# Gate projection of the merge phase moved into the last mixer trip, with early evacuation of the first unit's logits

A Trainium2 kernel in raw Bass, reviewed for correctness before it was run.

## The reference

~~~python
import math
import jax, jax.numpy as jnp
from jax import lax
import numpy as np
D_MODEL = 1024
BATCH = 1
SEQ = 512
DEPTH = 1
CHUNK = 64
D_SSM = D_MODEL // 2
SSM_GROUP = 16
N_GROUPS = D_SSM // SSM_GROUP
STATE = 64
N_HEADS = 8
HEAD_DIM = 64
D_ATTN = N_HEADS * HEAD_DIM
D_IN = D_SSM + 3 * D_ATTN
D_FF = 4 * D_MODEL
Q_BLOCK = 128
EPS = 1e-6
DT_MIN = 1e-3
DT_MAX = 1e-1
def rmsnorm(x, g):
    xf = x.astype(jnp.float32)
    y = xf * lax.rsqrt(jnp.mean(xf * xf, axis=-1, keepdims=True) + EPS)
    return (y * g.astype(jnp.float32)).astype(x.dtype)
def s5_branch(u, A_re, A_im, log_dt, B_re, B_im, C_re, C_im, D_skip, w_glu, b_glu):
    f32 = jnp.float32
    bsz, seq, _ = u.shape
    uf = u.astype(f32)
    ug = uf.reshape(bsz, seq, N_GROUPS, SSM_GROUP)
    lam = lax.complex(A_re.astype(f32), A_im.astype(f32))
    dt = jnp.exp(log_dt.astype(f32))[:, None]
    a_bar = jnp.exp(lam * dt)
    b_bar = ((a_bar - 1.0) / lam)[..., None] * lax.complex(B_re.astype(f32), B_im.astype(f32))
    bu = lax.complex(jnp.einsum('bsgc,gpc->bsgp', ug, b_bar.real),
                     jnp.einsum('bsgc,gpc->bsgp', ug, b_bar.imag))
    a = jnp.broadcast_to(a_bar, (1, seq, N_GROUPS, STATE))
    def combine(left, right):
        a_l, b_l = left
        a_r, b_r = right
        return a_r * a_l, a_r * b_l + b_r
    _, states = lax.associative_scan(combine, (a, bu), axis=1)
    y = (jnp.einsum('bsgp,gcp->bsgc', states.real, C_re.astype(f32))
         - jnp.einsum('bsgp,gcp->bsgc', states.imag, C_im.astype(f32)))
    y = y.reshape(bsz, seq, D_SSM) + D_skip.astype(f32) * uf
    y = jax.nn.gelu(y)
    y = y * jax.nn.sigmoid(y @ w_glu.astype(f32) + b_glu.astype(f32))
    return y.astype(u.dtype)
def stick_breaking_attention(q, k, v):
    f32 = jnp.float32
    bsz, seq, nh, dh = q.shape
    nb = seq // Q_BLOCK
    qb = q.astype(f32).reshape(bsz, nb, Q_BLOCK, nh, dh).transpose(1, 0, 2, 3, 4)
    kf = k.astype(f32)
    vf = v.astype(f32)
    key_pos = jnp.arange(seq)
    scale = HEAD_DIM ** -0.5
    def one_block(args):
        blk, q_blk = args
        q_pos = blk * Q_BLOCK + jnp.arange(Q_BLOCK)
        z = jnp.einsum('bqhd,bkhd->bhqk', q_blk, kf) * scale
        mask = key_pos[None, :] < q_pos[:, None]
        log_fail = jnp.where(mask, jax.nn.log_sigmoid(-z), 0.0)
        after = lax.cumsum(log_fail, axis=3, reverse=True) - log_fail
        log_w = jax.nn.log_sigmoid(z) + after
        w = jnp.where(mask, jnp.exp(log_w), 0.0)
        return jnp.einsum('bhqk,bkhd->bqhd', w, vf)
    out = lax.map(one_block, (jnp.arange(nb), qb))
    return out.transpose(1, 0, 2, 3, 4).reshape(bsz, seq, nh * dh).astype(q.dtype)
def first_inputs(seed: int = 0) -> dict:
    key = jax.random.key(seed)
    ks = jax.random.split(key, 22)
    f32 = jnp.float32
    def nrm(k, shape, scale):
        return jax.random.normal(k, shape, f32) * scale
    x = nrm(ks[0], (BATCH, SEQ, D_MODEL), 1.0)
    norm_mix = 1.0 + nrm(ks[1], (DEPTH, D_MODEL), 0.02)
    w_in = nrm(ks[2], (DEPTH, D_MODEL, D_IN), D_MODEL ** -0.5)
    A_re = -0.5 + nrm(ks[3], (DEPTH, N_GROUPS, STATE), 0.01)
    A_im = jnp.pi * jnp.arange(STATE, dtype=f32) + nrm(ks[4], (DEPTH, N_GROUPS, STATE), 0.01)
    log_dt = jax.random.uniform(ks[5], (DEPTH, N_GROUPS), f32, math.log(DT_MIN), math.log(DT_MAX))
    B_re = nrm(ks[6], (DEPTH, N_GROUPS, STATE, SSM_GROUP), (2 * SSM_GROUP) ** -0.5)
    B_im = nrm(ks[7], (DEPTH, N_GROUPS, STATE, SSM_GROUP), (2 * SSM_GROUP) ** -0.5)
    C_re = nrm(ks[8], (DEPTH, N_GROUPS, SSM_GROUP, STATE), STATE ** -0.5)
    C_im = nrm(ks[9], (DEPTH, N_GROUPS, SSM_GROUP, STATE), STATE ** -0.5)
    D_skip = nrm(ks[10], (DEPTH, D_SSM), 1.0)
    w_glu = nrm(ks[11], (DEPTH, D_SSM, D_SSM), D_SSM ** -0.5)
    b_glu = nrm(ks[12], (DEPTH, D_SSM), 0.02)
    w_up_ssm = nrm(ks[13], (DEPTH, D_SSM, D_MODEL), D_SSM ** -0.5)
    w_up_attn = nrm(ks[14], (DEPTH, D_ATTN, D_MODEL), D_ATTN ** -0.5)
    w_gate = nrm(ks[15], (DEPTH, D_MODEL, 2 * D_MODEL), D_MODEL ** -0.5)
    b_gate = nrm(ks[16], (DEPTH, 2 * D_MODEL), 0.02)
    w_out = nrm(ks[17], (DEPTH, D_MODEL, D_MODEL), D_MODEL ** -0.5)
    norm_mlp = 1.0 + nrm(ks[18], (DEPTH, D_MODEL), 0.02)
    w_ff1 = nrm(ks[19], (DEPTH, D_MODEL, D_FF), D_MODEL ** -0.5)
    w_ff2 = nrm(ks[20], (DEPTH, D_FF, D_MODEL), D_FF ** -0.5)
    norm_final = 1.0 + nrm(ks[21], (D_MODEL,), 0.02)
    return {"x": x, "norm_mix": norm_mix, "w_in": w_in, "A_re": A_re, "A_im": A_im,
            "log_dt": log_dt, "B_re": B_re, "B_im": B_im, "C_re": C_re, "C_im": C_im,
            "D_skip": D_skip, "w_glu": w_glu, "b_glu": b_glu, "w_up_ssm": w_up_ssm,
            "w_up_attn": w_up_attn, "w_gate": w_gate, "b_gate": b_gate, "w_out": w_out,
            "norm_mlp": norm_mlp, "w_ff1": w_ff1, "w_ff2": w_ff2, "norm_final": norm_final}
def first_block(x, norm_mix, w_in, A_re, A_im, log_dt, B_re, B_im, C_re, C_im, D_skip, w_glu, b_glu,
              w_up_ssm, w_up_attn, w_gate, b_gate, w_out, norm_mlp, w_ff1, w_ff2, norm_final):
    h = x
    bsz, seq, _ = x.shape
    for l in range(DEPTH):
        u = rmsnorm(h, norm_mix[l])
        proj = u @ w_in[l]
        u_ssm, q, k, v = jnp.split(proj, [D_SSM, D_SSM + D_ATTN, D_SSM + 2 * D_ATTN], axis=-1)
        y_ssm = s5_branch(u_ssm, A_re[l], A_im[l], log_dt[l], B_re[l], B_im[l], C_re[l], C_im[l],
                          D_skip[l], w_glu[l], b_glu[l])
        y_attn = stick_breaking_attention(q.reshape(bsz, seq, N_HEADS, HEAD_DIM),
                                          k.reshape(bsz, seq, N_HEADS, HEAD_DIM),
                                          v.reshape(bsz, seq, N_HEADS, HEAD_DIM))
        gates = jax.nn.sigmoid((u @ w_gate[l] + b_gate[l]).astype(jnp.float32)).astype(u.dtype)
        g_ssm, g_attn = jnp.split(gates, 2, axis=-1)
        merged = g_ssm * (y_ssm @ w_up_ssm[l]) + g_attn * (y_attn @ w_up_attn[l])
        h = h + merged @ w_out[l]
        hid = jax.nn.relu(rmsnorm(h, norm_mlp[l]) @ w_ff1[l])
        h = h + (hid * hid) @ w_ff2[l]
    return rmsnorm(h, norm_final)
DEPTH_2 = 2
PLE_DIM = 256
N_MIXERS = 2
GLA_HEADS = 4
GLA_KEY_DIM = D_MODEL // 2
GLA_VAL_DIM = D_MODEL
GLA_DK = GLA_KEY_DIM // GLA_HEADS
GLA_DV = GLA_VAL_DIM // GLA_HEADS
GLA_GATE_RANK = 16
GLA_GATE_NORMALIZER = 16.0
GLA_CHUNK = 64
GLA_IN = 2 * GLA_KEY_DIM + 2 * GLA_VAL_DIM + GLA_GATE_RANK
FOX_HEADS = 16
FOX_WIDTH = D_MODEL
FOX_HD = FOX_WIDTH // FOX_HEADS
FOX_BLOCK = 128
FOX_IN = 4 * FOX_WIDTH + FOX_HEADS
N_GLA = (DEPTH_2 + 1) // 2
N_FOX = DEPTH_2 // 2
def rms_norm(x, g):
    xf = x.astype(jnp.float32)
    y = xf * lax.rsqrt(jnp.mean(xf * xf, axis=-1, keepdims=True) + EPS)
    return (y * g.astype(jnp.float32)).astype(x.dtype)
def to_heads(t, n_heads):
    b, s, w = t.shape
    return t.reshape(b, s, n_heads, w // n_heads).transpose(0, 2, 1, 3)
def gla_chunked(q, k, v, log_a):
    b_, h_, s_, dk = q.shape
    dv = v.shape[-1]
    n = s_ // GLA_CHUNK
    q = q.reshape(b_, h_, n, GLA_CHUNK, dk)
    k = k.reshape(b_, h_, n, GLA_CHUNK, dk)
    v = v.reshape(b_, h_, n, GLA_CHUNK, dv)
    cum = jnp.cumsum(log_a.reshape(b_, h_, n, GLA_CHUNK, dk), axis=3)
    q_in = q * jnp.exp(cum)
    k_in = k * jnp.exp(-cum)
    causal = jnp.tril(jnp.ones((GLA_CHUNK, GLA_CHUNK), dtype=bool))
    attn = jnp.where(causal, jnp.einsum('bhncd,bhnjd->bhncj', q_in, k_in), 0.0)
    o_intra = jnp.einsum('bhncj,bhnjv->bhncv', attn, v)
    cum_last = cum[:, :, :, -1:, :]
    k_dec = k * jnp.exp(cum_last - cum)
    decay_chunk = jnp.exp(cum_last[:, :, :, 0, :])
    def step(state, inp):
        k_n, v_n, d_n = inp
        new_state = state * d_n[..., None] + jnp.einsum('bhcd,bhcv->bhdv', k_n, v_n)
        return new_state, state
    xs = (jnp.moveaxis(k_dec, 2, 0), jnp.moveaxis(v, 2, 0), jnp.moveaxis(decay_chunk, 2, 0))
    init = jnp.zeros((b_, h_, dk, dv), jnp.float32)
    _, states = lax.scan(step, init, xs)
    o_inter = jnp.einsum('bhncd,nbhdv->bhncv', q_in, states)
    return (o_intra + o_inter).reshape(b_, h_, s_, dv)
def gla_mixer(h, w_in, w_a2, b_a, o_gain, w_out):
    b_, s_, _ = h.shape
    proj = h @ w_in
    q, k, v, g, a_lr = jnp.split(
        proj, [GLA_KEY_DIM, 2 * GLA_KEY_DIM, 2 * GLA_KEY_DIM + GLA_VAL_DIM, 2 * GLA_KEY_DIM + 2 * GLA_VAL_DIM], axis=-1)
    log_a = jax.nn.log_sigmoid((a_lr @ w_a2).astype(jnp.float32) + b_a.astype(jnp.float32)) / GLA_GATE_NORMALIZER
    qh = to_heads(q, GLA_HEADS).astype(jnp.float32) * (GLA_DK ** -0.5)
    kh = to_heads(k, GLA_HEADS).astype(jnp.float32)
    vh = to_heads(v, GLA_HEADS).astype(jnp.float32)
    ah = to_heads(log_a, GLA_HEADS)
    o = gla_chunked(qh, kh, vh, ah).astype(h.dtype)
    o = rms_norm(o.transpose(0, 2, 1, 3), o_gain).reshape(b_, s_, GLA_VAL_DIM)
    return (o * jax.nn.silu(g)) @ w_out
def fox_attention(q, k, v, log_f):
    b_, h_, s_, d = q.shape
    nq = s_ // FOX_BLOCK
    c = jnp.cumsum(log_f, axis=-1)
    q_blocks = jnp.moveaxis(q.reshape(b_, h_, nq, FOX_BLOCK, d), 2, 0)
    c_blocks = jnp.moveaxis(c.reshape(b_, h_, nq, FOX_BLOCK), 2, 0)
    starts = jnp.arange(nq, dtype=jnp.int32) * FOX_BLOCK
    key_pos = jnp.arange(s_, dtype=jnp.int32)
    scale = FOX_HD ** -0.5
    def block(args):
        qb, cb, start = args
        q_pos = start + jnp.arange(FOX_BLOCK, dtype=jnp.int32)
        logits = (jnp.einsum('bhqd,bhkd->bhqk', qb, k).astype(jnp.float32) * scale
                  + cb[..., :, None] - c[..., None, :])
        mask = key_pos[None, :] <= q_pos[:, None]
        probs = jax.nn.softmax(jnp.where(mask, logits, -jnp.inf), axis=-1)
        return jnp.einsum('bhqk,bhkd->bhqd', probs.astype(v.dtype), v)
    out = lax.map(block, (q_blocks, c_blocks, starts))
    return jnp.moveaxis(out, 0, 2).reshape(b_, h_, s_, d)
def fox_mixer(h, w_in, b_f, q_gain, k_gain, w_out):
    b_, s_, _ = h.shape
    proj = h @ w_in
    q, k, v, g, f_logit = jnp.split(proj, [FOX_WIDTH, 2 * FOX_WIDTH, 3 * FOX_WIDTH, 4 * FOX_WIDTH], axis=-1)
    log_f = jax.nn.log_sigmoid(f_logit.astype(jnp.float32) + b_f.astype(jnp.float32))
    qh = rms_norm(to_heads(q, FOX_HEADS), q_gain)
    kh = rms_norm(to_heads(k, FOX_HEADS), k_gain)
    vh = to_heads(v, FOX_HEADS)
    o = fox_attention(qh, kh, vh, log_f.transpose(0, 2, 1))
    o = o.transpose(0, 2, 1, 3).reshape(b_, s_, FOX_WIDTH)
    return (o * jax.nn.silu(g)) @ w_out
def second_inputs(seed: int = 0) -> dict:
    key = jax.random.key(seed)
    ks = jax.random.split(key, 20)
    f32 = jnp.float32
    nrm = lambda k, shape, fan_in: jax.random.normal(k, shape, f32) * (fan_in ** -0.5)
    gain = lambda k, shape: 1.0 + 0.02 * jax.random.normal(k, shape, f32)
    return {
        "x": jax.random.normal(ks[0], (BATCH, SEQ, D_MODEL), f32),
        "p": jax.random.normal(ks[1], (DEPTH_2, BATCH, SEQ, PLE_DIM), f32),
        "norm_mixer": gain(ks[2], (DEPTH_2, D_MODEL)),
        "gla_w_in": nrm(ks[3], (N_GLA, D_MODEL, GLA_IN), D_MODEL),
        "gla_w_a2": nrm(ks[4], (N_GLA, GLA_GATE_RANK, GLA_KEY_DIM), GLA_GATE_RANK),
        "gla_b_a": 0.1 * jax.random.normal(ks[5], (N_GLA, GLA_KEY_DIM), f32),
        "gla_o_norm": gain(ks[6], (N_GLA, GLA_DV)),
        "gla_w_out": nrm(ks[7], (N_GLA, GLA_VAL_DIM, D_MODEL), GLA_VAL_DIM),
        "fox_w_in": nrm(ks[8], (N_FOX, D_MODEL, FOX_IN), D_MODEL),
        "fox_b_f": 2.0 + 0.5 * jax.random.normal(ks[9], (N_FOX, FOX_HEADS), f32),
        "fox_q_norm": gain(ks[10], (N_FOX, FOX_HD)),
        "fox_k_norm": gain(ks[11], (N_FOX, FOX_HD)),
        "fox_w_out": nrm(ks[12], (N_FOX, FOX_WIDTH, D_MODEL), FOX_WIDTH),
        "ple_proj": nrm(ks[13], (DEPTH_2, PLE_DIM, D_MODEL), PLE_DIM),
        "ple_gate": nrm(ks[14], (DEPTH_2, D_MODEL, D_MODEL), D_MODEL),
        "ple_norm": gain(ks[15], (DEPTH_2, D_MODEL)),
        "final_norm": gain(ks[16], (D_MODEL,)),
    }
def second_block(x, p, norm_mixer, gla_w_in, gla_w_a2, gla_b_a, gla_o_norm, gla_w_out,
              fox_w_in, fox_b_f, fox_q_norm, fox_k_norm, fox_w_out,
              ple_proj, ple_gate, ple_norm, final_norm):
    h = x
    for i in range(DEPTH_2):
        hn = rms_norm(h, norm_mixer[i])
        j = i // N_MIXERS
        if i % N_MIXERS == 0:
            h = h + gla_mixer(hn, gla_w_in[j], gla_w_a2[j], gla_b_a[j], gla_o_norm[j], gla_w_out[j])
        else:
            h = h + fox_mixer(hn, fox_w_in[j], fox_b_f[j], fox_q_norm[j], fox_k_norm[j], fox_w_out[j])
        h = h + (p[i] @ ple_proj[i]) * jax.nn.sigmoid(rms_norm(h, ple_norm[i]) @ ple_gate[i])
    return rms_norm(h, final_norm)
def setup_inputs(seed=0):
    out = dict(first_inputs(seed))
    for name, value in second_inputs(seed + 1).items():
        if name != "x":
            out[name + "_2"] = value
    return out
def reference(
    x, norm_mix, w_in, A_re, A_im, log_dt, B_re, B_im, C_re, C_im, D_skip, w_glu, b_glu,
    w_up_ssm, w_up_attn, w_gate, b_gate, w_out, norm_mlp, w_ff1, w_ff2, norm_final, p_2,
    norm_mixer_2, gla_w_in_2, gla_w_a2_2, gla_b_a_2, gla_o_norm_2, gla_w_out_2, fox_w_in_2,
    fox_b_f_2, fox_q_norm_2, fox_k_norm_2, fox_w_out_2, ple_proj_2, ple_gate_2, ple_norm_2,
    final_norm_2,
):
    x = first_block(
        x, norm_mix, w_in, A_re, A_im, log_dt, B_re, B_im, C_re, C_im, D_skip, w_glu, b_glu,
        w_up_ssm, w_up_attn, w_gate, b_gate, w_out, norm_mlp, w_ff1, w_ff2, norm_final,
    )
    return second_block(
        x, p_2, norm_mixer_2, gla_w_in_2, gla_w_a2_2, gla_b_a_2, gla_o_norm_2, gla_w_out_2,
        fox_w_in_2, fox_b_f_2, fox_q_norm_2, fox_k_norm_2, fox_w_out_2, ple_proj_2, ple_gate_2,
        ple_norm_2, final_norm_2,
    )
_drawn_inputs = setup_inputs
def setup_inputs(seed=0):
    import zlib
    import numpy as np
    out = dict(_drawn_inputs(seed))
    spreads = {}
    factors = {'norm_mix': 4.43,
     'A_re': 200.0,
     'A_im': 2.676,
     'log_dt': 2.805,
     'B_re': 3.722,
     'B_im': 3.753,
     'C_re': 3.796,
     'C_im': 3.806,
     'b_glu': 8.0,
     'b_gate': 8.0,
     'norm_mlp': 2.819,
     'norm_mixer_2': 2.876,
     'gla_o_norm_2': 5.788,
     'fox_q_norm_2': 8.0,
     'fox_k_norm_2': 8.0,
     'ple_norm_2': 200.0,
     'final_norm_2': 20.519}
    for name, (base, spread) in spreads.items():
        noise = np.random.default_rng([zlib.crc32(name.encode()), seed]).standard_normal(out[name].shape)
        drawn = base * np.exp(spread * noise) if base else spread * noise
        out[name] = __import__('jax').numpy.asarray(drawn.astype(out[name].dtype))
    for name, factor in factors.items():
        out[name] = (out[name] * factor).astype(out[name].dtype)
    return out
~~~

## The kernel before

This version passed the check below.

Parts that the change does not touch are left out, as marked.

~~~python
from contextlib import ExitStack
import concourse.bass as bass
import concourse.mybir as mybir
import numpy as np
F32 = mybir.dt.float32
F32R = mybir.dt.float32r
U32 = mybir.dt.uint32
I32 = mybir.dt.int32
ALU = mybir.AluOpType
ACT = mybir.ActivationFunctionType
AX = mybir.AxisListType
P = 128
T = 512
D = 1024
DC = D // P
TT = T // P
DH = 512
HC = DH // P
FFB = 8
S5_PAIRS = 16
GLA_H = 4
GLA_N = 8
GLA_C = 64
FOX_PAIRS = 8
EPS = 1e-6
NEG = -1e30
ROUND = 12582912.0
TWO_PI = float(np.nextafter(np.float32(2 * np.pi), np.float32(0)))
UW = 2048
U_MIX, N_MIX = 0, 8
U_MERGE = U_MIX + N_MIX
MERGE_BLOCKS = [2, 2, 4, 2, 2, 4, 4, 2, 2, 2, 2, 4, 4]
U_OUT = U_MERGE + len(MERGE_BLOCKS)
U_FF = U_OUT + 4
U_ALR = U_FF + 4 * FFB
U_GLA = U_ALR + 1
U_GLAG = U_GLA + 2 * GLA_H
U_GLAO = U_GLAG + 4
U_PLE0 = U_GLAO + 4
U_F = U_PLE0 + 5
U_FOX = U_F + 1
U_FOXO = U_FOX + 2 * FOX_PAIRS
U_PLE1 = U_FOXO + 4
NU = U_PLE1 + 5
BLOCKS = ([2] * N_MIX + MERGE_BLOCKS + [2] * 4 + [2, 2, 4, 4] * FFB + [1] + [2] * (2 * GLA_H + 8)
          + [8, 2, 2, 2, 2] + [1] + [2] * (2 * FOX_PAIRS + 4) + [8, 2, 2, 2, 2])
DONE = [0]
for _b in BLOCKS:
    DONE.append(DONE[-1] + _b)
assert len(BLOCKS) == NU
VEC = {}
# ... lines 52 to 58 left out
NVEC = _at
CST = {}
# ... lines 61 to 65 left out
NCST = _at
KB_AT = {0: 0, 1: 512, 3: 896, 2: 1024}
QB_AT = {3: 0, 2: 512, 0: 896, 1: 1024}
NZ = 1280
QB_GROUPS = ((3,), (2, 0), (1,))
QB_COL = {3: 0, 2: 1, 0: 2, 1: 3}
# ... lines 72 to 85 left out
def build(nc, wstream, xT, pT, vecs_d, cst_d, s5p_d, cpad_d, wa2_d, outT):
    ctx = ExitStack()
    with ctx:
        def sb(name, shape, dt=F32, stack=ctx):
            return stack.enter_context(nc.sbuf_tensor(name, shape, dt))
        def sem(name):
            return ctx.enter_context(nc.semaphore(name))
# ... lines 93 to 120 left out
        with scope() as m:
            ys = sb("ys", [P, HC, T], F32, m)
            ya = sb("ya", [P, HC, T], F32, m)
            with scope() as e:
                tvec = sb("tvec", [P, T], F32, e)
                s5p = sb("s5p", [P, 24, S5_PAIRS], F32, e)
                BT = sb("BT", [P, HC, 2, P], F32, e)
# ... lines 128 to 161 left out
            with scope() as s:
# ... lines 163 to 165 left out
                alo = sb("alo", [P, HC, T], F32R, s)
                gate = sb("gate", [P, 2, 4, T], F32, s)
                glu = sb("glu", [P, 2, T], F32, s)
                mg = glu
# ... lines 170 to 228 left out
        ps = ctx.enter_context(nc.psum_tensor("ps", [P, 8, 512], F32))
        flat = ps[:, :, :].rearrange("p b n -> p (b n)")
        SS_BANK = (7, 4, 7, 7, 7, 7, 7)
        RMS_BANK2 = 3
        H_BASE = (None, 0, 64, 72, 80, 88, 96)
        BOTH = 2
        N_CST = 10
        X_PARTS = 4
        KV_FIRST = (0, 1, 4)
# ... lines 238 to 245 left out
        hi_done, lo_done = sem("weights_hi_done"), sem("weights_lo_done")
        block_done = sem("block_done")
        act_own, dve_own, pool_own = sem("act_own_steps"), sem("dve_own_steps"), sem("pool_own_steps")
        consts_ready, bias_ready = sem("consts_ready"), sem("bias_ready")
        sq_done, acc_done, ss_done = sem("norm_squares"), sem("norm_chunk_sums"), sem("norm_sums")
        sq2_done, acc2_done = sem("norm2_squares"), sem("norm2_chunk_sums")
        rs_done, bc_done, un_done, u_hi, u_ready = sem("norm_rms"), sem("norm_rms_spread"), sem("norm_scaled"), sem("norm_hi"), sem("u_ready")
        gss_done, fln_done, fy_done = sem("gla_sums"), sem("fox_norm_log"), sem("fox_norm_guess")
        h_added = sem("h_added")
        h_normed = sem("h_normed")
        s5_exp, s5_arg, s5_trig = sem("s5_exp"), sem("s5_arg"), sem("s5_trig")
        B_ready, BT_done = sem("s5_B_scaled"), sem("s5_B_transposed")
        bs_ready, nim_ready = sem("s5_B_staged"), sem("s5_C_ready")
        q_hi, qk_ready, vT_ready, uch_ready = sem("qk_hi"), sem("qk_ready"), sem("vT_ready"), sem("u_ssm_ready")
        v_tr, v_hi, v_ready = sem("v_transposed"), sem("v_hi"), sem("v_ready")
        phase_ready, table_ready = sem("s5_phase"), sem("s5_tables")
        bu_done, bu_used, z5_done, z5_used, rot_out, y5_done, ys_done = (sem("s5_" + n) for n in (
            "bu", "bu_used", "state", "state_used", "rotated", "y", "chunk"))
        z_done, l_done, sp_done, l_hi, l_ready, tri_done = (sem("att_" + n) for n in (
            "scores", "log1p", "softplus", "fail_hi", "fail_ready", "logw"))
        w_hi, w_ready, pv_done, ya_done = sem("att_w_hi"), sem("att_w_ready"), sem("att_out"), sem("att_stored")
        ye_hi, y_ready, sig_evac, y2_mult, up_evac, mg_done, mg_hi, mg_ready = (sem("merge_" + n) for n in (
            "hi", "branch_ready", "sigmoid", "glu", "up", "sum", "sum_hi", "sum_ready"))
        rl_done, hd_done, hd_hi, hd_ready = sem("relu_done"), sem("hid_done"), sem("hid_hi"), sem("hid_ready")
        alr_ready, la_mm, la_abs, la_ln, cum_done = (sem("gla_" + n) for n in (
            "lowrank", "gate_logits", "gate_evac", "gate_log", "cum"))
        dec_in, dec_done, in_done, in_hi, in_ready = (sem("gla_" + n) for n in (
            "decay_in", "decays", "scaled", "scaled_hi", "scaled_ready"))
        kd_tr, kd_hi, kd_ready, gv_hi, gv_ready = (sem("gla_" + n) for n in (
            "k_transposed", "k_hi", "k_ready", "v_hi", "v_ready"))
        ai_mm, ai_done, ai_hi, ai_ready = (sem("gla_" + n) for n in ("attn", "attn_masked", "attn_hi", "attn_ready"))
        kv_mm, st_done, st_hi, st_ready = (sem("gla_" + n) for n in ("kv", "state", "state_hi", "state_ready"))
        go_mm, otm_done, ot_done, go_done = (sem("gla_" + n) for n in (
            "out", "out_normed", "out_transposed", "stored"))
        g_evac, prod_done, gated, gated_hi = (sem("gate_" + n) for n in ("silu", "product", "u", "u_hi"))
        fox_silu = sem("fox_silu")
        f_evac, f_ln_done, f_min, c_ready, f_exp = (sem("fox_" + n) for n in ("f_in", "f_log", "f_min", "c_ready", "f_one"))
        qk_copy, qk_sq, qk_ss, qk_n, fq_hi, fq_ready = (sem("fox_" + n) for n in (
            "qk", "squares", "sums", "qk_normed", "qk_hi", "qk_ready"))
        fvT_ready, g_copy, fv_tr, fv_hi, fv_ready = (sem("fox_" + n) for n in ("vT", "g", "v_transposed", "v_hi", "v_ready"))
        cm_ready, fz_done, max_done, exp_done, p_done, pt_done, pt_hi, pt_ready, fpv_done, fo_done = (
            sem("fox_" + n) for n in ("bias", "scores", "max", "exp", "probs", "transposed", "probs_hi", "probs_ready",
                                      "pv", "stored"))
        pe_hi, pe_ready, pp_done, sg_done = sem("ple_hi"), sem("ple_ready"), sem("ple_proj"), sem("ple_sigmoid")
        sgp = sem("ple_gated")
        out_ready = sem("out_ready")
        def norm_chunk_sum(waits, eng, j, c):
            waits.wait_ge(sq_done, DC * j + c + 1)
            if c >= 2:
                waits.wait_ge(acc_done, (DC - 1) * j + c - 1)
            eng.tensor_tensor(acc[:, :], sq[:, 0, :] if c == 1 else acc[:, :], sq[:, c % 2, :], ALU.add).then_inc(acc_done, 1)
        def norm_chunk_sums(waits, eng, j):
            for c in range(1, DC - 1):
                norm_chunk_sum(waits, eng, j, c)
        block = ctx.enter_context(nc.Block())
        @block.sync
        def _(sp):
            sp.dma_start(s5p[:, 0:3, :], s5p_d[:, 0:48].rearrange("p (a b) -> p a b", a=3)).then_inc(par_in, 16)
            a, b = CST["ones"]
            sp.dma_start(ones[:, :], cst_d[:, a:b]).then_inc(first_in, 16)
            for k in range(X_PARTS):
                c = slice(k * DC // X_PARTS, (k + 1) * DC // X_PARTS)
                sp.dma_start(h[:, c, :], xT[:, c, :]).then_inc(x_in[k], 16)
            sp.dma_start(vecs[:, :], vecs_d).then_inc(first_in, 16)
            a, b = CST["ident"]
            sp.dma_start(ident[:, :], cst_d[:, a:b]).then_inc(first_in, 16)
            for n in range(2):
                sp.dma_start(wraw[:, n, :], wstream[n]).then_inc(landed[n], 16)
            sp.dma_start(s5b[:, 0:2, :], s5p_d[:, 48:].rearrange("p (a b) -> p a b", a=2)).then_inc(B_in, 16)
# ... lines 315 to 395 left out
        def _(pe):
# ... lines 397 to 402 left out
            def gemm(n, slot, blocks, cols, hi, lo, by_k=False, k_wait=None, part=None):
# ... lines 404 to 406 left out
                def step(b, k):
                    col, w0, kc, x0, bank = b
                    three(ps[:, bank, :], wh[:, w0 + k, col:col + P], wl[:, w0 + k, col:col + P],
                          hi[:, x0 + k, :], lo[:, x0 + k, :], k == 0, k == kc - 1,
                          block_done if k == kc - 1 else None)
                if by_k:
                    for k in range(blocks[0][2]):
# ... lines 414 to 427 left out
            def gemm_part(n, k, b):
# ... lines 429 to 431 left out
                three(ps[:, b, :], wh[:, k, cols], wl[:, k, cols], uhi[:, k, :], ulo[:, k, :], k == 0, k == DC - 1,
                      block_done if k == DC - 1 else None)
            def two(bank):
                return [(0, 0, DC, 0, bank), (P, 0, DC, 0, bank + 1)]
            def one(k):
                return [(k * P, 0, DC, 0, k)]
            def u_wait(j):
# ... lines 439 to 471 left out
            def mixer(i, last=False):
# ... lines 473 to 503 left out
                                mm = nc.tensor.matmul(zf[:, at:at + n], lhs[:, :], part[:, KB_AT[kc]:KB_AT[kc] + n],
                                                      start=False, stop=False, skip_group_check=True)
                    mm.then_inc(tri_done, 1)
                def weigh_values(hh):
                    pe.wait_ge(w_ready, i * 2 + (hh + 1))
                    for kb in range(TT):
                        n = T - kb * P
                        three(ps[:, Z0, kb * P:], vhi[:, kb, :], vlo[:, kb, :], athi[:, KB_AT[kb]:KB_AT[kb] + n],
                              atlo[:, KB_AT[kb]:KB_AT[kb] + n], kb == 0, kb == TT - 1,
                              pv_done if kb == TT - 1 else None)
                def y(p):
                    pe.wait_ge(rot_out, i * 4 + (p + 1))
                    pe.wait_ge(nim_ready, i + 1)
                    nc.tensor.matmul(ps[:, YB, :], Cs[:, p, 0, :], rout1[:, 0, :], start=(p == 0), stop=False)
                    mm = nc.tensor.matmul(ps[:, YB, :], Cn[:, p, :], rout1[:, 1, :], start=False, stop=(p == 3))
                    mm.then_inc(y5_done, 1)
                scores(0)
                bu(0)
                pe.wait_ge(v_ready, i + 1)
                gemm(i * 2 + 2, 0, one(0), 256, uhi, ulo)
                bu(1)
                gemm(i * 2 + 2, 0, one(1), 256, uhi, ulo, part=range(DC // 2))
                log_weights(0)
                y(0)
                bu(2)
                weigh_values(0)
                scores(1)
                gemm(i * 2 + 2, 0, one(1), 256, uhi, ulo, part=range(DC // 2, DC // 2 + 1))
                y(1)
                bu(3)
                gemm(i * 2 + 2, 0, one(1), 256, uhi, ulo, part=range(DC // 2 + 1, DC))
                if not last:
                    pe.wait_ge(qk_ready, i * 2 + 3)
                    gemm(i * 2 + 3, 1, one(0), 256, uhi, ulo)
                log_weights(1)
                y(2)
                if not last:
                    pe.wait_ge(qk_ready, i * 2 + 4)
                    gemm(i * 2 + 3, 1, one(1), 256, uhi, ulo)
                    transpose_values(i + 1)
                weigh_values(1)
                y(3)
                pe.wait_ge(ya_done, i * 2 + 2)
            def merge():
                n = U_MERGE
                pe.wait_ge(ya_done, 2 * HC)
                gemm(n + 1, (n + 1) % 2, two(2), 256, uhi, ulo)
                pe.wait_ge(ys_done, HC)
                pe.wait_ge(y_ready, HC)
                gemm(n + 2, (n + 2) % 2, [(m * P, 0, HC, 0, 4 + m) for m in range(4)], 512, yhi, ylo)
                pe.wait_ge(sig_evac, 2)
                gemm(n + 3, (n + 3) % 2, two(0), 256, uhi, ulo)
                pe.wait_ge(sig_evac, 4)
                gemm(n + 4, (n + 4) % 2, two(2), 256, uhi, ulo)
                def up(k, bank):
                    blocks = [(0, 0, HC, 0, bank), (P, 0, HC, 0, bank + 1)]
                    pe.wait_ge(lo_done, k + 1)
                    gemm_up(k, blocks, bank)
                def gemm_up(k, blocks, bank):
                    slot = k % 2
                    wh = whi[:, slot, :].rearrange("p (k c) -> p k c", c=256)
                    wl = wlo[:, slot, :].rearrange("p (k c) -> p k c", c=256)
                    for m in range(2):
                        for b, (xh, xl) in enumerate(((yhi, ylo), (ahi, alo))):
                            for kk in range(HC):
                                w = b * HC + kk
                                three(ps[:, bank + 2 * m + b, :], wh[:, w, m * P:(m + 1) * P], wl[:, w, m * P:(m + 1) * P],
                                      xh[:, kk, :], xl[:, kk, :], kk == 0, kk == HC - 1,
                                      block_done if kk == HC - 1 else None)
                pe.wait_ge(y_ready, 3 * HC)
                pe.wait_ge(sig_evac, 12)
                up(n + 5, 0)
                up(n + 6, 4)
                pe.wait_ge(up_evac, 4)
                gemm(n + 7, (n + 7) % 2, two(0), 256, uhi, ulo)
                gemm(n + 8, (n + 8) % 2, two(2), 256, uhi, ulo)
                pe.wait_ge(sig_evac, 14)
                gemm(n + 9, (n + 9) % 2, two(0), 256, uhi, ulo)
                pe.wait_ge(sig_evac, 16)
                gemm(n + 10, (n + 10) % 2, two(2), 256, uhi, ulo)
                pe.wait_ge(up_evac, 8)
                up(n + 11, 4)
                pe.wait_ge(sig_evac, 20)
                up(n + 12, 0)
                n = U_OUT
                pe.wait_ge(up_evac, 12)
                gemm(n, n % 2, two(4), 256, mhi, mlo, True, lambda k: pe.wait_ge(mg_ready, k + 1))
                gemm(n + 1, (n + 1) % 2, two(6), 256, mhi, mlo)
                pe.wait_ge(up_evac, 16)
                gemm(n + 2, (n + 2) % 2, two(0), 256, mhi, mlo)
                gemm(n + 3, (n + 3) % 2, two(2), 256, mhi, mlo)
            ADDED_FF = DC
            def ff(i):
                for q in range(2):
# ... lines 598 to 603 left out
                    pe.wait_ge(h_added, at - 4)
                    gemm(n, s, two(a), 256, uhi, ulo, True, first)
                    gemm(n + 1, 1 - s, two(a + 2), 256, uhi, ulo)
                    pe.wait_ge(h_added, at)
                    gemm(n + 2, s, [(m * P, 0, 4, 0, b + m) for m in range(4)], 512, hdhi, hdlo, True,
# ... lines 609 to 618 left out
            def gla_values(i):
# ... lines 620 to 624 left out
                for t in range(TT):
                    tok = slice(t * P, (t + 1) * P)
                    for k in range(DC):
                        three(ps[:, 2 + t // 2, (t % 2) * 256:(t % 2) * 256 + 256], uhi[:, k, tok], ulo[:, k, tok],
                              wh[:, k, :], wl[:, k, :], k == 0, k == DC - 1,
                              block_done if k == DC - 1 and t % 2 else None)
            def gla_head(i, last=False):
                pe.wait_ge(in_done, i * 3 + 3)
# ... lines 633 to 640 left out
                n = i * 2 + (U_GLA + 2)
                gemm(n, U_GLA % 2, one(0), 256, uhi, ulo, part=range(3))
                pe.wait_ge(kd_ready, i + 1)
                pe.wait_ge(gv_ready, i + 1)
                for c in range(GLA_N - 1):
                    rows = slice(64 * (c % 2), 64 * (c % 2) + 64)
                    keys = slice((c // 2) * P, (c // 2 + 1) * P)
                    three(kv_sums(c), kdhi[rows, keys], kdlo[rows, keys], gvhi[rows, c // 2, :], gvlo[rows, c // 2, :],
                          True, True, kv_mm)
                gemm(n, U_GLA % 2, one(0), 256, uhi, ulo, part=range(3, DC))
                gemm(n, U_GLA % 2, one(1), 256, uhi, ulo)
                pe.wait_ge(ai_ready, i + 1)
                pe.wait_ge(st_done, i * (GLA_N - 1) + (GLA_N - 1))
# ... lines 654 to 665 left out
                else:
                    gemm(U_GLAG + 1, (U_GLAG + 1) % 2, two(2), 256, uhi, ulo)
                pe.wait_ge(otm_done, i + 1)
                for dv in range(2):
# ... lines 670 to 672 left out
            def residual_gemm(n, added, k_wait):
                for b in range(4):
                    if b >= 2:
                        pe.wait_ge(h_added, added + 2 * (b - 1))
                    gemm(n + b, (n + b) % 2, two(2 * (b % 2)), 256, uhi, ulo, b == 0, k_wait if b == 0 else None)
            def gate_gemm(n):
                for b in range(2, 4):
                    pe.wait_ge(g_evac, 2 * (b - 1))
                    gemm(n + b, (n + b) % 2, two(2 * (b % 2)), 256, uhi, ulo)
            def ple_proj(layer, n, j):
                pe.wait_ge(pe_ready, 2 * layer + 2)
# ... lines 684 to 686 left out
                for m in range(DC):
# ... lines 688 to 693 left out
                    for k in range(2):
                        three(ps[:, 4 + m % 3, :], wh[:, k, m * P:(m + 1) * P], wl[:, k, m * P:(m + 1) * P], pehi[:, k, :],
                              pelo[:, k, :], k == 0, k == 1, block_done if k == 1 else None)
            def ple_gate(layer, n, j):
                for b in range(4):
                    if b >= 2:
                        pe.wait_ge(sg_done, 8 * layer + 2 * (b - 1))
                    gemm(n + b, (n + b) % 2, two(2 * (b % 2)), 256, uhi, ulo, b == 0, u_wait(j) if b == 0 else None)
            TB = 5
            tf = flat[:, TB * 512:TB * 512 + NZ]
# ... lines 704 to 713 left out
            def fox(i, last=False):
# ... lines 715 to 752 left out
                if not last:
                    gemm(i * 2 + (U_FOX + 2), U_FOX % 2, one(0), 256, uhi, ulo)
                transpose_probs(0)
                scores(1)
                if not last:
                    pe.wait_ge(g_copy, i + 1)
                    gemm(i * 2 + (U_FOX + 2), U_FOX % 2, one(1), 256, uhi, ulo)
                weigh_values(0)
                transpose_probs(1)
                if not last:
                    fox_qk_sums(i + 1)
                    pe.wait_ge(qk_copy, i * 2 + 4)
                    gemm(i * 2 + (U_FOX + 3), (U_FOX + 1) % 2, one(0), 256, uhi, ulo)
                weigh_values(1)
                if not last:
                    fox_transpose_values(i + 1)
                    gemm(i * 2 + (U_FOX + 3), (U_FOX + 1) % 2, one(1), 256, uhi, ulo)
            pe.wait_ge(first_in, 48)
            norm_sums(0)
            norm_spread(0)
            gemm(0, 0, two(0), 256, uhi, ulo, True, u_wait(0))
            pe.wait_ge(qk_ready, 2)
            gemm(1, 1, one(0), 256, uhi, ulo)
            s5_prepare()
            gemm(1, 1, one(1), 256, uhi, ulo)
            transpose_values(0)
            pe.wait_ge(consts_ready, 6)
# ... lines 780 to 810 left out
            pe.wait_ge(qk_copy, 2)
            gemm(U_FOX + 1, (U_FOX + 1) % 2, two(0), 256, uhi, ulo)
            fox_transpose_values(0)
            with nc.tensor.Fori(0, FOX_PAIRS - 1) as i:
# ... lines 815 to 822 left out
        def _(act):
            own = Chain(act, act_own)
            A = nc.scalar.activation
            def copy(out, in_, scale=1.0):
                return A(out, in_, ACT.Copy, scale=scale)
            def split_hi(n, slot, parity_turn, done_before=None):
                act.wait_ge(landed[slot], parity_turn * 16 + 16)
                if done_before is not None:
                    act.wait_ge(block_done, done_before)
                copy(whi[:, slot, :], wraw[:, slot, :]).then_inc(hi_done, 1)
            def split_static(n):
                if n < NU:
                    split_hi(n, n % 2, n // 2, DONE[n - 1] if n >= 2 else None)
            def square(j, c):
                if j == 0:
# ... lines 838 to 872 left out
            def evac_qk(i):
                act.wait_ge(block_done, i * 4 + 2)
                copy(qkhi[:, 0, :], ps[:, 0, :], 0.125).then_inc(q_hi, 1)
                copy(qkhi[:, 1, :], ps[:, 1, :]).then_inc(q_hi, 1)
            def evac_v(i):
                act.wait_ge(block_done, i * 4 + 3)
                copy(vT[:, :], ps[:, 0, :]).then_inc(vT_ready, 1)
            def values_hi(i):
                act.wait_ge(v_tr, i + 1)
                copy(vhi[:, :, :], ps[:, 0, :].rearrange("p (t c) -> p t c", t=TT)).then_inc(v_hi, 1)
            def evac_u(i):
                act.wait_ge(block_done, i * 4 + 4)
                copy(uch[:, :], ps[:, 1, :]).then_inc(uch_ready, 1)
            def table(i, p):
# ... lines 887 to 892 left out
            def mixer(i, last=False):
                def log1p(hh):
                    act.wait_ge(z_done, i * 2 + (hh + 1))
                    own.do(A(att[:, :], zf, ACT.Abs))
                    own.sync()
                    own.do(A(att[:, :], att[:, :], ACT.Exp, scale=-1.0))
                    own.sync()
                    A(att[:, :], att[:, :], ACT.Ln, bias=one_b).then_inc(l_done, 1)
                def fail_hi(hh):
                    act.wait_ge(sp_done, i * 2 + (hh + 1))
                    copy(athi[:, :], att[:, :]).then_inc(l_hi, 1)
                def weights(hh):
                    act.wait_ge(tri_done, i * 2 + (hh + 1))
                    own.do(A(att[:, :], zf, ACT.Exp))
                    own.sync()
                    copy(athi[:, :], att[:, :]).then_inc(w_hi, 1)
                def load_exp():
                    own.sync()
                    own.do(A(biases[:, 6:7], zero_b, ACT.Exp))
                def store(hh):
                    act.wait_ge(pv_done, i * 2 + (hh + 1))
                    rows = slice(64 * hh, 64 * hh + 64)
                    copy(ya[rows, i, :], ps[rows, Z0, :]).then_inc(ya_done, 1)
                log1p(0)
                split_hi(None, 1, i + 1, i * 4 + 4)
                fail_hi(0)
                weights(0)
                table(i, 2)
                store(0)
                table(i, 3)
                load_exp()
                log1p(1)
                if not last:
                    evac_qk(i + 1)
                fail_hi(1)
                if not last:
                    split_hi(None, 0, i + 2, i * 4 + 6)
                weights(1)
                if not last:
                    evac_v(i + 1)
                    table(i + 1, 0)
                store(1)
                if not last:
                    values_hi(i + 1)
                    table(i + 1, 1)
                    act.wait_ge(ys_done, i + 1)
                    evac_u(i + 1)
                    act.wait_ge(bu_done, i * 4 + 4)
                    copy(Bs[:, :, :], BT[:, i + 1, :, :]).then_inc(bs_ready, 1)
            def merge():
                n = U_MERGE
                for c in range(HC):
                    act.wait_ge(ys_done, c + 1)
                    own.do(A(ys[:, c, :], ys[:, c, :], ACT.Gelu_apprx_tanh))
                own.sync()
                for c in range(HC):
                    copy(yhi[:, c, :], ys[:, c, :]).then_inc(ye_hi, 1)
                act.wait_ge(ya_done, 2 * HC)
                for c in range(HC):
                    copy(ahi[:, c, :], ya[:, c, :]).then_inc(ye_hi, 1)
                def gates(unit, branch, m):
                    for b in range(2):
                        act.wait_ge(block_done, DONE[unit] + b + 1)
                        A(gate[:, branch, m % 4 + b, :], ps[:, 2 * branch + b, :], ACT.Sigmoid,
                          bias=vec("b_gate", DC * branch + m + b)).then_inc(sig_evac, 1)
                    split_static(unit + 2)
                gates(n, 0, 0)
                gates(n + 1, 1, 0)
                for m in range(4):
                    act.wait_ge(block_done, DONE[n + 2] + m + 1)
                    if m >= 2:
                        act.wait_ge(y2_mult, m - 1)
                    A(glu[:, m % 2, :], ps[:, 4 + m, :], ACT.Sigmoid, bias=vec("b_glu", m)).then_inc(sig_evac, 1)
                split_static(n + 4)
                for m in range(HC):
                    act.wait_ge(y2_mult, m + 1)
                    copy(yhi[:, m, :], ys[:, m, :]).then_inc(ye_hi, 1)
                gates(n + 3, 0, 2)
                gates(n + 4, 1, 2)
                def sums_hi(unit, m0):
                    for m in range(m0, m0 + 2):
                        act.wait_ge(mg_done, m + 1)
                        copy(mhi[:, m, :], mg[:, m % 2, :]).then_inc(mg_hi, 1)
                    split_static(unit + 2)
                sums_hi(n + 5, 0)
                sums_hi(n + 6, 2)
                for k in range(4):
                    gates(n + 7 + k, k % 2, 4 + 2 * (k // 2))
                sums_hi(n + 11, 4)
                sums_hi(n + 12, 6)
                split_squares(U_OUT, 1)
            def split_squares(n, j, between=None):
                for k in range(4):
                    if k < 3:
                        split_static(n + 2 + k)
                    if k == 1 and between is not None:
                        between()
# ... lines 990 to 992 left out
            def ff(i, last=False):
                for q in range(2):
                    n = U_FF + 4 * q
                    turn = i * 4
                    base = i * 24 + (DONE[U_FF] + 12 * q)
                    a = 4 * q
                    hid = i * 8 + 4 * q
                    def relu(m):
                        act.wait_ge(block_done, base + (m + 1))
                        A(rl[:, m % 2, :], ps[:, a + m, :], ACT.Relu).then_inc(rl_done, 1)
                    def hid_hi(m):
# ... lines 1004 to 1023 left out
            def gla_prepare():
                act.wait_ge(block_done, DONE[U_ALR + 1])
                copy(alr[0:16, :], ps[0:16, 2, :]).then_inc(alr_ready, 1)
                split_static(U_ALR + 2)
# ... lines 1028 to 1045 left out
            def gla_head(i, last=False):
                act.wait_ge(kd_tr, i + 1)
                copy(kdhi[:, :], ps[:, 4, :]).then_inc(kd_hi, 1)
                act.wait_ge(block_done, i * 4 + (DONE[U_GLA] + 4))
                copy(gvhi[:, :, :], flat[:, 1024:2048].rearrange("p (t c) -> p t c", t=TT)).then_inc(gv_hi, 1)
                split_hi(None, (U_GLA + 3) % 2, i + (U_GLA + 3) // 2)
# ... lines 1052 to 1056 left out
                if not last:
                    split_hi(None, U_GLA % 2, i + (U_GLA + 4) // 2, i * 4 + (DONE[U_GLA] + 6))
                for t in range(TT):
                    if t % 2 == 0:
# ... lines 1061 to 1071 left out
            def gate_evac(n):
                for b in range(4):
                    for k in range(2):
                        act.wait_ge(block_done, DONE[n + b] + k + 1)
                        A(gr[:, 2 * b + k, :], ps[:, 2 * (b % 2) + k, :], ACT.Silu).then_inc(g_evac, 1)
                    if b < 3:
# ... lines 1078 to 1086 left out
            def ple_norm(layer, n, j):
                def evac(m):
                    act.wait_ge(block_done, DONE[n] + m + 1)
                    copy(pp[:, m, :], ps[:, 4 + m % 3, :]).then_inc(pp_done, 1)
                for m in range(7):
# ... lines 1092 to 1099 left out
            def ple_gate(layer, n):
                for b in range(4):
                    for k in range(2):
                        m = 2 * b + k
                        act.wait_ge(block_done, DONE[n + b] + k + 1)
                        if m >= 2:
                            act.wait_ge(h_added, 80 + 16 * layer + m - 1)
                        A(sg[:, m % 2, :], ps[:, 2 * (b % 2) + k, :], ACT.Sigmoid).then_inc(sg_done, 1)
                    if b < 3:
                        split_static(n + b + 2)
# ... lines 1110 to 1113 left out
            def fox_prepare():
                act.wait_ge(block_done, DONE[U_F + 1])
                own.do(A(fl[:, 0, :], ps[0:16, 2, :], ACT.Identity, bias=vecs[0:16, VEC["fox_b_f"]:VEC["fox_b_f"] + 1]))
                own.sync()
# ... lines 1118 to 1125 left out
            def fox_evac(i, k):
                act.wait_ge(block_done, i * 4 + (DONE[U_FOX] + 1 + k))
                copy(qk[:, k, :], ps[:, k, :]).then_inc(qk_copy, 1)
            def fox_squares(i):
# ... lines 1130 to 1139 left out
            def fox_v_evac(i):
                act.wait_ge(block_done, i * 4 + (DONE[U_FOX] + 3))
                copy(fvT[:, :], ps[:, 0, :]).then_inc(fvT_ready, 1)
            def fox_values_hi(i):
                act.wait_ge(fv_tr, i + 1)
                copy(fvhi[:, :, :], ps[:, 7, :].rearrange("p (t c) -> p t c", t=TT)).then_inc(fv_hi, 1)
            def fox_g_evac(i):
                act.wait_ge(block_done, i * 4 + (DONE[U_FOX] + 4))
                copy(gr[:, i, :], ps[:, 1, :]).then_inc(g_copy, 1)
            def fox(i, last=False):
# ... lines 1150 to 1169 left out
                else:
                    act.wait_ge(g_copy, FOX_PAIRS)
                    for c in range(DC):
                        A(gr[:, c, :], gr[:, c, :], ACT.Silu).then_inc(fox_silu, 1)
                probs_hi(0)
                exps(1)
# ... lines 1176 to 1180 left out
                if not last:
                    fox_qk_norm(i + 1)
                    split_hi(None, U_FOX % 2, i + (U_FOX + 4) // 2, i * 4 + (DONE[U_FOX] + 6))
                    fox_v_evac(i + 1)
                else:
                    gated_hi_half(1, range(DC - 1))
                store(1)
                if not last:
                    fox_qk_hi(i + 1)
                    fox_values_hi(i + 1)
                    fox_g_evac(i + 1)
                    split_hi(None, (U_FOX + 1) % 2, i + (U_FOX + 5) // 2, i * 4 + (DONE[U_FOX] + 8))
            act.wait_ge(bias_ready, 1)
            s5_prepare()
# ... lines 1195 to 1219 left out
            gla_decays(0)
            act.wait_ge(block_done, DONE[U_GLA + 1])
            split_static(U_GLA + 2)
            gla_in_hi(0)
# ... lines 1224 to 1259 left out
        def _(dve):
            own = Chain(dve, dve_own)
            V = nc.vector
# ... lines 1263 to 1455 left out
            def merge():
                n = U_MERGE
                for c in range(2 * HC):
                    dve.wait_ge(ye_hi, c + 1)
# ... lines 1460 to 1463 left out
                for m in range(HC):
                    dve.wait_ge(sig_evac, 4 + m + 1)
                    V.tensor_tensor(ys[:, m, :], ys[:, m, :], glu[:, m % 2, :], ALU.mult).then_inc(y2_mult, 1)
                split_static(n + 4)
# ... lines 1468 to 1471 left out
                split_static(n + 6)
                def up(unit, m0, bank):
                    for m in range(m0, m0 + 2):
                        b = bank + 2 * (m - m0)
                        for br in range(2):
                            dve.wait_ge(block_done, DONE[unit] + 2 * (m - m0) + br + 1)
                            g = gate[:, br, m % 4, :]
                            V.tensor_tensor(g, ps[:, b + br, :], g, ALU.mult).then_inc(up_evac, 1)
                        dve.wait_ge(up_evac, 2 * m + 2)
                        if m >= 2:
                            dve.wait_ge(mg_ready, m - 1)
                        V.tensor_tensor(mg[:, m % 2, :], gate[:, 0, m % 4, :], gate[:, 1, m % 4, :],
                                        ALU.add).then_inc(mg_done, 1)
                        if m > m0:
# ... lines 1486 to 1497 left out
            def residual(n, banks, between=None):
                for b in range(4):
                    for k in range(2):
                        dve.wait_ge(block_done, DONE[n + b] + k + 1)
                        m = 2 * b + k
                        V.tensor_tensor(h[:, m, :], ps[:, banks[b] + k, :], h[:, m, :], ALU.add).then_inc(h_added, 1)
# ... lines 1504 to 1507 left out
            def ff(i, last=False):
                for q in range(2):
# ... lines 1510 to 1522 left out
                    def add(m, bank):
                        dve.wait_ge(block_done, base + (5 + m))
                        V.tensor_tensor(h[:, m, :], ps[:, bank, :], h[:, m, :], ALU.add).then_inc(h_added, 1)
                    square(0)
# ... lines 1527 to 1571 left out
            def gla_scale(i):
                dve.wait_ge(dec_done, i + 1)
                dve.wait_ge(block_done, i * 4 + (DONE[U_GLA] + 2))
                V.scalar_tensor_tensor(qin[:, :], ps[:, 0, :], float(P) ** -0.5, eq[:, :], ALU.mult,
                                       ALU.mult).then_inc(in_done, 1)
# ... lines 1577 to 1583 left out
            def gla_head(i, last=False):
# ... lines 1585 to 1595 left out
                NS = GLA_N - 1
# ... lines 1597 to 1908 left out
def kernel(**inputs):
# ... lines 1910 to 1919 left out
    args = [nc.dram_tensor(n, v.shape, mybir.dt.from_np(v.dtype), kind="ExternalInput").ap() for n, v in arrays.items()]
    args.append(nc.dram_tensor("outT", (P, DC, T), F32, kind="ExternalOutput").ap())
# ... lines 1922 to 1926 left out
~~~

## The change

The last mixer trip leaves the tensor engine two idle places where earlier trips compute the next head pair's value and SSM projections. The change puts the second gate unit (`U_MERGE + 1`) there, in banks 0 and 1. To free those banks, ScalarE first copies the first gate unit's raw logits into `gate[:, 0, 0:2, :]` and signals `gate_copied`. The merge phase then applies the sigmoid to those logits in place, reads the second unit from banks 0 and 1, and starts its remaining matmuls sooner.

~~~diff
--- before.py
+++ after.py
@@ -277,9 +277,9 @@
         kv_mm, st_done, st_hi, st_ready = (sem("gla_" + n) for n in ("kv", "state", "state_hi", "state_ready"))
         go_mm, otm_done, ot_done, go_done = (sem("gla_" + n) for n in (
             "out", "out_normed", "out_transposed", "stored"))
         g_evac, prod_done, gated, gated_hi = (sem("gate_" + n) for n in ("silu", "product", "u", "u_hi"))
-        fox_silu = sem("fox_silu")
+        fox_silu, gate_copied = sem("fox_silu"), sem("gate_logits_copied")
         f_evac, f_ln_done, f_min, c_ready, f_exp = (sem("fox_" + n) for n in ("f_in", "f_log", "f_min", "c_ready", "f_one"))
         qk_copy, qk_sq, qk_ss, qk_n, fq_hi, fq_ready = (sem("fox_" + n) for n in (
             "qk", "squares", "sums", "qk_normed", "qk_hi", "qk_ready"))
         fvT_ready, g_copy, fv_tr, fv_hi, fv_ready = (sem("fox_" + n) for n in ("vT", "g", "v_transposed", "v_hi", "v_ready"))
@@ -533,28 +533,31 @@
                 bu(3)
                 gemm(i * 2 + 2, 0, one(1), 256, uhi, ulo, part=range(DC // 2 + 1, DC))
                 if not last:
                     pe.wait_ge(qk_ready, i * 2 + 3)
-                    gemm(i * 2 + 3, 1, one(0), 256, uhi, ulo)
+                else:
+                    pe.wait_ge(gate_copied, 1)
+                gemm(i * 2 + 3, 1, one(0), 256, uhi, ulo)
                 log_weights(1)
                 y(2)
                 if not last:
                     pe.wait_ge(qk_ready, i * 2 + 4)
-                    gemm(i * 2 + 3, 1, one(1), 256, uhi, ulo)
+                else:
+                    pe.wait_ge(gate_copied, 2)
+                gemm(i * 2 + 3, 1, one(1), 256, uhi, ulo)
+                if not last:
                     transpose_values(i + 1)
                 weigh_values(1)
                 y(3)
                 pe.wait_ge(ya_done, i * 2 + 2)
             def merge():
                 n = U_MERGE
                 pe.wait_ge(ya_done, 2 * HC)
-                gemm(n + 1, (n + 1) % 2, two(2), 256, uhi, ulo)
                 pe.wait_ge(ys_done, HC)
                 pe.wait_ge(y_ready, HC)
                 gemm(n + 2, (n + 2) % 2, [(m * P, 0, HC, 0, 4 + m) for m in range(4)], 512, yhi, ylo)
-                pe.wait_ge(sig_evac, 2)
+                pe.wait_ge(sig_evac, 4)
                 gemm(n + 3, (n + 3) % 2, two(0), 256, uhi, ulo)
-                pe.wait_ge(sig_evac, 4)
                 gemm(n + 4, (n + 4) % 2, two(2), 256, uhi, ulo)
                 def up(k, bank):
                     blocks = [(0, 0, HC, 0, bank), (P, 0, HC, 0, bank + 1)]
                     pe.wait_ge(lo_done, k + 1)
@@ -923,8 +926,12 @@
                 load_exp()
                 log1p(1)
                 if not last:
                     evac_qk(i + 1)
+                else:
+                    for b in range(2):
+                        act.wait_ge(block_done, DONE[U_MERGE] + b + 1)
+                        copy(gate[:, 0, b, :], ps[:, b, :]).then_inc(gate_copied, 1)
                 fail_hi(1)
                 if not last:
                     split_hi(None, 0, i + 2, i * 4 + 6)
                 weights(1)
@@ -952,9 +959,15 @@
                     copy(ahi[:, c, :], ya[:, c, :]).then_inc(ye_hi, 1)
                 def gates(unit, branch, m):
                     for b in range(2):
                         act.wait_ge(block_done, DONE[unit] + b + 1)
-                        A(gate[:, branch, m % 4 + b, :], ps[:, 2 * branch + b, :], ACT.Sigmoid,
+                        logits = ps[:, 2 * branch + b, :]
+                        if unit == n:
+                            act.wait_ge(gate_copied, b + 1)
+                            logits = gate[:, 0, b, :]
+                        elif unit == n + 1:
+                            logits = ps[:, b, :]
+                        A(gate[:, branch, m % 4 + b, :], logits, ACT.Sigmoid,
                           bias=vec("b_gate", DC * branch + m + b)).then_inc(sig_evac, 1)
                     split_static(unit + 2)
                 gates(n, 0, 0)
                 gates(n + 1, 1, 0)
~~~

## The check

The check is the build for the chip, then a run in the instruction-level simulator with its race detector on. The run must end, and the outputs must be finite and agree with the reference within bounds. The ways it can end:

A. it passes
B. a data race: two accesses to the same memory (SBUF, PSUM or DRAM) that nothing orders, a PSUM bank conflict among them
C. a semaphore race: a wait that different increments can meet, or an increment or clear that is not ordered with a wait and can change what the wait sees
D. deadlock or hang: instructions wait on each other for ever, whether the build finds the cycle, the simulator stops, or the run times out
E. NaN or inf turns up in an output or on the way
F. wrong values: finite, but they differ from the reference by more than the check allows
G. a read of memory that was never written or still holds another tile's data, or an access out of bounds
H. the build refuses the kernel: no space, an operand or instruction that the hardware rules do not allow, or a check of the builder such as low-precision accumulation
I. the chip stops the program with an error

## The review, before the run

**Unit and slot.** For `i = 3`, `gemm(i * 2 + 3, 1, ...)` is unit 9 = `U_MERGE + 1` in slot 1. ScalarE splits it in every trip with `split_hi(None, 1, i + 1, i * 4 + 4)`, so `landed[1]` must reach 80 and `block_done` 16. Both hold. The GpSimd half is out of view. Earlier trips need it at the same place, so it is probably unconditional.

**Counts.** `DONE[8]` is 16. Unit 8 ends its blocks at 17 and 18, which are the values the copies wait for. Unit 9 gives 19 and 20, which `gates(n + 1, ...)` awaits as `DONE[9] + b + 1`. Unit 10 starts at 21, as `DONE[n + 2] + m + 1` expects. `gate_copied` gets two increments, both from ScalarE. `sig_evac` keeps its order.

**Deadlock.** The copies stand where `evac_qk(i + 1)` stands in other trips, which waits for the same `block_done` value, 4i + 6. The last part of unit 8 precedes the new PE wait. No new cycle appears.

**PSUM.** Bank 0 is rewritten only after `gate_copied` 1, bank 1 after 2. Unit `n + 3` overwrites banks 0 and 1 after `sig_evac` 4, correctly raised from 2. Banks 2 and 3 were already free at `ya_done` 8, because the old unit `n + 1` was written there after that wait. Reads and writes of one bank are therefore ordered, as the Trainium skill's page "PSUM — Partial Sum Buffer" requires.

**Same-engine read after write.** The in-place sigmoid waits for `gate_copied, b + 1`, so it sees the copy finished.

**SBUF, the place that deserves the least trust.** `gate` is allocated under `with scope() as s:`, a sibling of `with scope() as e:` inside `m`. When `e` closes, its bytes are free, so `s` starts at the same address. Scope `e` holds `tvec`, `s5p`, `BT` and very likely the other mixer buffers. Before the change, `gate` was first written in `merge()`, after `ys_done` 4 and `ya_done` 8 had retired the mixer. Now it is written in the middle of the last mixer trip, and no allocation moved.

The offset can be estimated. Three hidden lines precede `alo`. If they are `yhi`, `ylo` and `ahi` at 8 KiB each, `gate` starts 32 KiB into the region, and the copies fill 32 to 36 KiB. In `e`, `tvec` + `s5p` + `BT` end at 7.5 KiB. The attention buffers alone (three of 1280 floats, plus q/k and v pairs) need nearly 30 KiB more. The S5 tables, rotated inputs, states and `rout1` add several 4 KiB buffers. So 32 to 36 KiB almost certainly lies inside `e`.

At the copies, `log1p(1)` has been issued, PE still owes `log_weights(1)`, `y(2)`, `weigh_values(1)` and `y(3)`, and the S5 work of pairs 2 and 3 can still be running.

- Dead by then: `qkhi`/`qklo` after `scores(1)`, `BT`. Landing in `qkhi`/`qklo` or `BT` is safe and ordered through `z_done` or `block_done`.
- S5 tables, state or `rout1`, or `att`: VectorE or another engine may use them with nothing ordered against the copy. That is a data race.
- `vhi`/`vlo` or the C matrices: PE still reads them, but the contents are destroyed.
- `athi`/`atlo`: rewritten before the sigmoid reads the logits, so they are destroyed.

`gate_copied` orders banks 0 and 1 only. No visible line waits for the mixer's SBUF buffers to retire before `copy(gate[:, 0, b, :], ps[:, b, :])`. Most of the region is live at that time, and S5 buffers appear to come first in `e`. The hidden layout could still make it safe.

**Numerics and shapes.** The copy is fp32 to fp32, and bias and sigmoid are applied afterwards as before. `one(0)`/`one(1)` select the same columns as `two`. These are safe.

Chances: A 34%, B 43%, C 1%, D 3%, E 1%, F 16%, G 1%, H 1%, I 0%.

Forecast: B.

## The result

The version failed with a data race.

~~~text
RaceCondition: Single-core race (core 0)
WRITE(gate) without proper synchronization with prior op WRITE(att) which is Activation instruction #161, but this WRITE is only synchronized with Activation instructions through #160.
Prior Instruction I-5202 : ACT Activation wait:S[act_own_steps]>=62 out=[dt.float32@att_set:[[1280, 128], [1, 1280]]] in=[dt.float32@att_set:[[1280, 128], [1, 1280]], dt.float32@biases_set+1:[[7, 128], [1, 1]], 1, 0] func=ActivationFunctionType.Ln  update:S[att_log1p]++1
Current Instruction I-5204 : ACT Activation wait:S[block_done]>=17 out=[dt.float32@gate_set:[[4096, 128], [1, 512]]] in=[dt.float32@ps_set:[[4096, 128], [1, 512]], 0, 1, 0] func=ActivationFunctionType.Copy  update:S[gate_logits_copied]++1
~~~

## The repair

A later version passed the same check. Against the failing version:

~~~diff
--- before.py
+++ after.py
@@ -924,19 +924,19 @@
                 store(0)
                 table(i, 3)
                 load_exp()
                 log1p(1)
                 if not last:
                     evac_qk(i + 1)
                 else:
                     for b in range(2):
                         act.wait_ge(block_done, DONE[U_MERGE] + b + 1)
-                        copy(gate[:, 0, b, :], ps[:, b, :]).then_inc(gate_copied, 1)
+                        copy(ph[:, b, :], ps[:, b, :]).then_inc(gate_copied, 1)
                 fail_hi(1)
                 if not last:
                     split_hi(None, 0, i + 2, i * 4 + 6)
                 weights(1)
                 if not last:
                     evac_v(i + 1)
                     table(i + 1, 0)
                 store(1)
                 if not last:
@@ -957,19 +957,19 @@
                 act.wait_ge(ya_done, 2 * HC)
                 for c in range(HC):
                     copy(ahi[:, c, :], ya[:, c, :]).then_inc(ye_hi, 1)
                 def gates(unit, branch, m):
                     for b in range(2):
                         act.wait_ge(block_done, DONE[unit] + b + 1)
                         logits = ps[:, 2 * branch + b, :]
                         if unit == n:
                             act.wait_ge(gate_copied, b + 1)
-                            logits = gate[:, 0, b, :]
+                            logits = ph[:, b, :]
                         elif unit == n + 1:
                             logits = ps[:, b, :]
                         A(gate[:, branch, m % 4 + b, :], logits, ACT.Sigmoid,
                           bias=vec("b_gate", DC * branch + m + b)).then_inc(sig_evac, 1)
                     split_static(unit + 2)
                 gates(n, 0, 0)
                 gates(n + 1, 1, 0)
                 for m in range(4):
                     act.wait_ge(block_done, DONE[n + 2] + m + 1)
~~~

## Which parts matter

Each of these was run through the same check:

- only the part of the repair at lines 933 to 933 (from `copy(gate[:, 0, b, :], ps[:, b, :]).then_inc(gate_copied, 1)`) of the failing version: read memory that it had not written, or went out of bounds ("RuntimeError: Attempt to read data for sbuf tensor gate (id: 71) accessed memory that's potentially conflicting with /   - att (line 90, ")
- only the part of the repair at lines 966 to 966 (from `logits = gate[:, 0, b, :]`) of the failing version: failed with a data race, as before

## Why

The copies `copy(gate[:, 0, b, :], ps[:, b, :]).then_inc(gate_copied, 1)` write into bytes that the mixer still uses as `att`. `gate` is allocated under `with scope() as s:`, which opens after the sibling `with scope() as e:` inside `m`. The two scopes can therefore be given the same addresses. The declaration of `att` is left out, but the tool shows the overlap: it sets a write of `gate` against a write of `att`.

Before the change, `gate` was first written in `merge()`. The sigmoids stand there after `act.wait_ge(ys_done, c + 1)` and `act.wait_ge(ya_done, 2 * HC)`, so the mixer was finished with its buffers. The change moved the first write into the last mixer trip, between `log1p(1)` and `fail_hi(1)`.

On ScalarE the order in the code is:

1. `log1p(1)` ends with `A(att[:, :], att[:, :], ACT.Ln, bias=one_b).then_inc(l_done, 1)`. The wait in the message, `act_own_steps`>=62, is the `own.sync()` before this Ln. The Ln itself is not in `own.do` and increments only `l_done`.
2. The first copy waits for `block_done` at `DONE[U_MERGE] + 1`. `DONE[8]` is 16, so that is the >=17 in the message. This count comes from the tensor engine's unit 8 matmuls, which say nothing about the Ln.

The Ln is instruction #161. The copy is ordered only behind #160, presumably the Exp before it. Two writes to shared bytes have no order that the detector counts, and it stops there.

Ordering those two writes would not be enough (not run). After the Ln, the mixer still needs `att`: `fail_hi(1)` reads it after `sp_done`, and `weights(1)` writes all 1280 columns with `A(att[:, :], zf, ACT.Exp)`. A copy in between destroys the log1p results, or what has been computed from them in place, in the shared bytes. The later Exp destroys the saved logits before `gates(n, 0, 0)` reads them. The two lifetimes overlap, so the logits need other storage.

The repair gives them that. Line 933 writes the logits to `ph[:, b, :]`, which removes the conflicting write. Line 966 reads them back from `ph`. The runs of the parts show that both are needed:

- With only line 933, the race is not what stops the run. The read of `gate` is refused as conflicting with `att`. Nothing had written those bytes as `gate`, and this confirms the shared addresses independently.
- With only line 966, the copy still writes `gate`, and the race remains.

Together they cure the fault, since the full repair also passes the comparison with the reference.

The rest of the change did not have to be altered and passed as it stood with the repair: the `gate_copied` waits and counts, the move of unit `U_MERGE + 1` to banks 0 and 1, `pe.wait_ge(sig_evac, 4)`, and `logits = ps[:, b, :]`.

The evidence leaves some points open. The declaration and address of `ph` are not shown, so why it is free from the copy to the sigmoid rests on the passing run. The exact offset of `gate` within `att` is not shown. The first message also does not tell whether the copies overlap further mixer buffers.

## On a chip

It would do harm on a chip too, granted the same addresses: by the code, `weights(1)` rewrites all of `att` before `gates(n, 0, 0)` reads the saved logits, so the shared part of the gate is wrong whatever the timing, and the copy can also spoil the log1p values before they are used. The overlap of the two ScalarE writes is a smaller matter; the Trainium skill's page "ScalarE: Activation LUTs" says that back-to-back activations overlap by about 93 ns, but it shows no harm for such a pair of writes.

## The review in hindsight

The forecast was right, and the step that decided it was the allocation scope. The review saw that `gate` lives in `s`, a sibling of `e`, and that "Now it is written in the middle of the last mixer trip, and no allocation moved." It also named `att` among the buffers that would give a race.

One omission remains. For `att` it wrote that "VectorE or another engine may use them with nothing ordered against the copy". The reported conflict is on ScalarE itself, with the Ln of `log1p(1)` directly before the copies. The review noted that `log1p(1)` "has been issued" but did not ask whether it had finished. Its paragraph on the same engine covered only the sigmoid's read after the copy. The code shows the gap: the Ln is outside `own.do`, and no `own.sync()` stands between it and the first copy.

It could also have said that, for `att`, a wait would not repair the version, because `fail_hi(1)` and `weights(1)` still need that buffer. It made points of this kind for `vhi`/`vlo`, the C matrices and `athi`/`atlo`, but not for `att`.

## What to carry to other kernels

When a write is moved from one phase into an earlier one, find the scope in which its destination is allocated and list every buffer of the earlier phase that can share those bytes. A semaphore that protects the source, here PSUM banks 0 and 1, does not by itself protect the destination. Include the same engine's preceding instruction: program order alone did not count as order for this check. When storage is replaced, move the write and every read together, since either half alone failed here.
